# A change to a kernel

A Trainium2 kernel in Tile. Each change is traced through the code before it is run; then its result is given, and at the end why.

## The inputs

From the reference program:

~~~python
D_MODEL = 2048
BATCH = 1
SEQ = 256
DEPTH = 1
LRU_W = D_MODEL // 2
LRU_BLOCKS = 8
LRU_BW = LRU_W // LRU_BLOCKS
CONV_W = 4
LRU_C = 8.0
ATT_DV = 128
ATT_DQK = ATT_DV // 2
ATT_HEADS = (D_MODEL - LRU_W) // ATT_DV
ATT_QK = 2 * ATT_HEADS * ATT_DQK
ATT_V = ATT_HEADS * ATT_DV
MIX_W = LRU_W + ATT_V
IN_W = 2 * LRU_W + 2 * ATT_QK + ATT_V
Q_BLOCK = 128
REL_BUCKETS = 32
REL_MAX_DIST = 128
FFN_HIDDEN = int(math.ceil(8 * D_MODEL / 3 / 256)) * 256
PLE_DIM = 256
LN_EPS = 1e-5
ALPHA = (2 * DEPTH) ** 0.25
BETA = (8 * DEPTH) ** -0.25
kernel_name = "hymba_rglru_diffattn_deepnorm_ple"
_first_inputs = setup_inputs
_narrow_inputs = setup_inputs
~~~

The reference program's inputs, by name, type and shape:

~~~text
x: float32 [1, 256, 2048]
p: float32 [1, 1, 256, 256]
w_in: float32 [1, 2048, 5120]
conv_w: float32 [1, 4, 1024]
conv_b: float32 [1, 1024]
lru_wa: float32 [1, 8, 128, 128]
lru_ba: float32 [1, 8, 128]
lru_wx: float32 [1, 8, 128, 128]
lru_bx: float32 [1, 8, 128]
lru_lambda: float32 [1, 1024]
diff_lq1: float32 [1, 64]
diff_lk1: float32 [1, 64]
diff_lq2: float32 [1, 64]
diff_lk2: float32 [1, 64]
diff_subln_g: float32 [1, 128]
rel_bias: float32 [32, 8]
w_out: float32 [1, 2048, 2048]
ln1_g: float32 [1, 2048]
ln1_b: float32 [1, 2048]
w_ffn_gate: float32 [1, 2048, 5632]
w_ffn_up: float32 [1, 2048, 5632]
w_ffn_down: float32 [1, 5632, 2048]
ln2_g: float32 [1, 2048]
ln2_b: float32 [1, 2048]
w_ple_gate: float32 [1, 2048, 2048]
b_ple_gate: float32 [1, 2048]
w_ple_proj: float32 [1, 256, 2048]
ln3_g: float32 [1, 2048]
ln3_b: float32 [1, 2048]
~~~

## The kernel

This version passes the check below. Parts that the changes do not touch are left out, as marked.

~~~python
import math
from contextlib import ExitStack
import numpy as np
import concourse.bass as bass
import concourse.tile as tile
from concourse import mybir
from concourse._compat import with_exitstack
from concourse.masks import make_identity
F32 = mybir.dt.float32
F32R = mybir.dt.float32r
BF16 = mybir.dt.bfloat16
AF = mybir.ActivationFunctionType
ALU = mybir.AluOpType
AX = mybir.AxisListType
PSUM = bass.MemoryType.PSUM
DRAM = bass.MemoryType.DRAM
P = 128
D = 2048
S = 256
KT = D // P
NB = 8
H = 8
FH = 5632
FT = FH // P
PLE = 256
EPS = 1e-5
ALPHA = 2 ** 0.25
LAM_INIT = 0.8 - 0.6 * math.exp(0.0)
SUB_SCALE = 1.0 - LAM_INIT
NBUCKET = 32
MAXDIST = 128
NEG = -1e37
FPARTS = ((0, 16), (16, 16), (32, 12))
RW = 384
WARM = 8
XCHUNKS = ((0, 1), (1, 1), (2, 2), (4, 2), (6, 2), (8, 2), (10, 2), (12, 2), (14, 2))
FIRST = 3
BUFS = 3
NORM1 = ("H s0 H", "u00 u01", "z00", "z01 H", "t01 t00 s1 x02", "l00", "v10 l01 x11 H u10 t02",
         "y02 z10 H", "u03 v01 t11 z03 L L l02 t03", "v11 u13 l03 z13 L", "t10 y11 v12 v00", "u12 z12",
         "l10 t12 l11 v13 L t13 l12", "L H l13 v03", "v02 L", "H", "P", "r02 r11 E")
NORM2 = ("s0 H", "", "u00 x01 z00 H", "t00 L t01 u02", "y01 x03 l00 H z02", "t02", "s1 l01",
         "L x10 L l02 H L", "x12 u11 t10", "y10 z11 l10", "t12 t11", "l11 y12 H u13 z13",
         "l12 t03 y03 r10", "H P", "l03 L t13 l13", "r01", "L r12 r03")
NSM = 32 + 8 * 4 + 1 + 64
PAIRS = KT // 2
SEVEN = 3
class Stream:
    def __init__(self, nc, pool, srcs, after_load, sevens, by_dma):
        self.by_dma = by_dma
        self.nc, self.pool, self.srcs, self.after_load = nc, pool, srcs, after_load
        self.sevens = sevens
        self.order = [(n, j) for n in range(len(srcs)) for j in range(4 if n in sevens else 2)]
        self.place = {key: i for i, key in enumerate(self.order)}
        self.sums, self.sums_pool = {}, None
        self.loaded = self.released = self.his = self.los = 0
        self.freed = self.seen = 0
        self.w32, self.parts, self.jobs, self.spare = {}, {}, [], []
        self.unit = 0
        self.held = False
    def split(self, hi, lo, src):
        self.nc.scalar.copy(hi, src)
        self.nc.vector.tensor_tensor(lo, src, hi.bitcast(F32), ALU.subtract)
    def new_load(self, w=None):
        w = w if w is not None else self.pool.tile([P, 2048], F32, tag="w32", name="w32", bufs=BUFS)
        self.w32[self.loaded] = w
        self.loaded += 1
        return w
    def new_half(self):
        i = self.his
        if len(self.order) - i <= len(self.spare):
            wh, wl = self.spare[len(self.order) - i - 1]
        else:
            wh = self.pool.tile([P, 1024], F32R, tag="wh", name="wh", bufs=2 * BUFS)
            wl = self.pool.tile([P, 1024], F32R, tag="wl", name="wl", bufs=2 * BUFS)
        self.parts[self.order[i]] = wh, wl
        self.his += 1
        return wh, wl
    def load(self):
        while self.loaded < min(max(self.released, FIRST) + BUFS, len(self.srcs)):
            n = self.loaded
            w = self.new_load()
            if isinstance(self.srcs[n], tuple):
                for i, src in enumerate(self.srcs[n]):
                    dst = w[:, i * 1024:(i + 1) * 1024].rearrange("p (f c) -> p f c", f=4)
                    self.nc.sync.dma_start(dst, src)
            else:
                for c in (slice(0, 1024), slice(1024, 2048)) if n == FIRST else (slice(0, 2048),):
                    self.nc.sync.dma_start(w[:, c], self.srcs[n][:, c])
            if n in self.after_load:
                self.after_load[n]()
    def blocks(self, n):
        return self.w32[n].rearrange("p (g f k c) -> p g f k c", g=2, f=4, k=2)
    def source(self, i):
        n, j = self.order[i]
        if n in self.sevens and j:
            if j == 1:
                return self.blocks(n)[:, 1, :, 1, :], 512
            return self.sums[n][:, (j - 2) * 1024:(j - 1) * 1024], 1024
        return self.w32[n][:, j * 1024:j * 1024 + 1024], 1024
    def shaped(self, t, src, cols):
        return t[:, :cols].rearrange("p (f c) -> p f c", f=4) if cols == 512 else t
    def add_up(self, n, j):
        add = lambda out, a, b: self.nc.vector.tensor_tensor(out, a, b, ALU.add)
        b = self.blocks(n)
        if j == 0:
            self.sums[n] = self.sums_pool.tile([P, 2048], F32, tag="T", name="sums", bufs=2)
        t = self.sums[n].rearrange("p (i f c) -> p i f c", i=4, f=4)
        if j == 0:
            w = self.w32[n]
            diagonal = bass.AP(w.tensor, w.offset, [w.ap[0], [1024 + P, 2], [2 * P, 4], [1, P]])
            add(t[:, 0:2], diagonal, b[:, 1, :, 0, :].unsqueeze(1).broadcast_to([P, 2, 4, P]))
        else:
            t1, t2, t4 = t[:, 0], t[:, 2], t[:, 3]
            add(t2, t1, b[:, 1, :, 1, :])
            add(t4, t2, b[:, 0, :, 1, :])
    def prepare_lo(self):
        n, j = self.order[self.los]
        wh, wl = self.parts[n, j]
        src, cols = self.source(self.los)
        if (n, j) not in self.by_dma:
            wh, wl = (self.shaped(t, src, cols) for t in (wh, wl))
            self.nc.vector.tensor_tensor(wl, src, wh.bitcast(F32), ALU.subtract)
        self.released += j == 1
        self.los += 1
        self.load()
    def prepare_hi(self):
        n, j = self.order[self.his]
        src, cols = self.source(self.his)
        wh, wl = self.new_half()
        self.nc.scalar.copy(self.shaped(wh, src, cols), src)
        if (n, j) in self.by_dma:
            self.nc.scalar.mul(wl, wh.bitcast(F32), -1.0)
            self.nc.gpsimd.dma_start(wl, src, accum_op=ALU.add)
        if n in self.sevens and j < 2:
            self.add_up(n, j)
    def room(self):
        spare = len(self.spare) if len(self.order) - self.his <= len(self.spare) else 0
        return self.his < min(self.seen + 2 * BUFS + spare, len(self.order)) and self.order[self.his][0] < self.loaded
    def prepare(self):
        if self.los < self.his:
            self.prepare_lo()
        self.load()
        if self.room():
            self.prepare_hi()
    def tick(self, prepare=True):
        for job in list(self.jobs):
            job[0] -= 1
            if job[0] <= 0:
                try:
                    job[0] = next(job[1]) or 1
                except StopIteration:
                    self.jobs.remove(job)
        if prepare and not self.held:
            self.prepare()
        self.seen = self.freed
    def start(self, job, wait=1):
        self.jobs.append([wait, job])
    def half(self, n, j):
        i = self.place[n, j]
        while i >= 2 * FIRST and self.los <= i:
            self.prepare()
        return self.parts[n, j]
    def free(self, n=1):
        self.freed += n
    def take(self, n=1):
        self.unit += n
        return self.unit - n
@with_exitstack
def tile_hybrid_layer(ctx: ExitStack, tc: tile.TileContext, t: dict):
    nc = tc.nc
    const = ctx.enter_context(tc.tile_pool(name="const", bufs=1))
    dram = ctx.enter_context(tc.tile_pool(name="dram", bufs=1, space=DRAM))
    wp = ctx.enter_context(tc.tile_pool(name="wp", bufs=1))
    act = ctx.enter_context(tc.tile_pool(name="act", bufs=1))
    pm = ctx.enter_context(tc.tile_pool(name="pm", bufs=4, space=PSUM))
    pa = ctx.enter_context(tc.tile_pool(name="pa", bufs=1, space=PSUM))
    OUT01 = [(blk, kq) for kq in (0, 2, 1, 3) for blk in range(2)]
    srcs = [t["w_a"][b] for b in range(NB)]
    srcs += [t["w_v"][blk, kq] for blk in range(2) for kq in range(4)]
    for h in range(H):
        srcs += [t["w_a"][i + h] for i in (16, 24, 8)]
    srcs += [t["w_out"][blk, kq] for blk, kq in OUT01]
    srcs += [t["w_out"][blk, kq] for blk in (2, 3) for kq in range(4)]
    srcs += [t["w_pp"][u] for u in range(2)]
    sevens, by_dma = set(), set()
    for f0, nf in FPARTS:
        for f in range(f0, f0 + nf, 4):
            sevens.update(range(len(srcs) + PAIRS - SEVEN, len(srcs) + PAIRS))
            by_dma.update((len(srcs) + m, 1) for m in range(PAIRS - SEVEN - 3, PAIRS - SEVEN))
            srcs += [tuple(t[w][f:f + 4, :, 2 * P * j:2 * P * (j + 1)].rearrange("f p c -> p f c")
                           for w in ("w_gate", "w_up")) for j in range(PAIRS)]
        srcs += [t["w_down"][f0 // 4 + kq, blk] for kq in range(nf // 4) for blk in range(2)]
        srcs += [t["w_down"][f0 // 4 + kq, blk] for blk in range(2, 4) for kq in range(nf // 4)]
    srcs += [t["w_pg"][blk, kq] for blk in range(4) for kq in range(4)]
    after_load = {}
    st = Stream(nc, wp, srcs, after_load, sevens, by_dma)
    def bank(name):
        return pm.tile([P, 512], F32, tag="mm", name=name)
    def aux(name):
        return pa.tile([P, 512], F32, tag="aux", name=name, bufs=2)
    def feature_rows(ps, n, xhl, k0, k1):
        for k in range(k0, k1):
            wh, wl = st.half(n, k // 8)
            c = slice((k % 8) * P, (k % 8 + 1) * P)
            nc.tensor.matmul(ps, wh[:, c], xhl[:, k, :], start=(k == 0), stop=False)
            nc.tensor.matmul(ps[:, :S], wl[:, c], xhl[:, k, :S], start=False, stop=(k == KT - 1))
    def feature_major(xhl, name, units=1):
        n = st.take(units)
        pss = [bank(name) for _ in range(units)]
        for q in range(4):
            for u, ps in enumerate(pss):
                feature_rows(ps, n + u, xhl, 4 * q, 4 * q + 4)
                st.free(q % 2)
                st.tick()
        return pss if units > 1 else pss[0]
    def gather(out, ps):
        nc.scalar.copy(out, ps[:, S:])
        yield
        nc.vector.tensor_tensor(out, ps[:, :S], out, ALU.add)
    def token_rows(ps, n, ahl, i, k, h, first, last, cols=slice(0, 512)):
        wh, wl = st.half(n, i // 2)
        c = slice((i % 2) * 512 + cols.start, (i % 2) * 512 + cols.stop)
        ah = ahl[:, k, h * P:(h + 1) * P]
        al = ahl[:, k, S + h * P:S + (h + 1) * P]
        nc.tensor.matmul(ps, ah, wh[:, c], start=first, stop=False)
        nc.tensor.matmul(ps, ah, wl[:, c], start=False, stop=False)
        nc.tensor.matmul(ps, al, wh[:, c], start=False, stop=last)
    def token_major(ps, ahl, kq, first, last):
        n = st.take()
        for i in range(4):
            for h in range(2):
                token_rows(ps[h], n, ahl, i, 4 * kq + i, h, first and i == 0, last and i == 3)
            st.free(i % 2)
            st.tick()
    def token_halves(ps, ahl, kqs, first, last, then=None):
        n = st.take(len(kqs))
        for h in range(2):
            for u, kq in enumerate(kqs):
                for i in range(4):
                    f = first and u == 0 and i == 0
                    e = last and u == len(kqs) - 1 and i == 3
                    token_rows(ps[h], n + u, ahl, i, 4 * kq + i, h, f, e)
                    if i % 2:
                        st.free(h)
                        st.tick()
            if h == 0 and then is not None:
                next(then)
                st.start(then)
    mixer = ExitStack()
    mx = mixer.enter_context(tc.tile_pool(name="mx", bufs=1))
    zero = const.tile([P, 512], BF16, name="zero")
    nc.vector.memset(zero, 0.0)
    wps = bank("wps")
    for i in range(WARM):
        nc.tensor.matmul(wps, zero[:, :P], zero, start=True, stop=True)
    small = const.tile([P, NSM], F32, name="small")
    lq = const.tile([P, 4, 64], F32, name="lq")
    oh = mx.tile([NBUCKET, RW], F32, tag="sc", name="oh", bufs=2)
    rb = mx.tile([NBUCKET, H], F32, name="rb")
    conv_w = small[:, 0:32].rearrange("p (b t) -> p b t", t=4)
    conv_b, lru_ba, lru_bx, lru_lam = (small[:, 32 + 8 * i:40 + 8 * i] for i in range(4))
    ln_cols = {n: small[:, 33 + 32 * n:65 + 32 * n].rearrange("p (a k) -> p a k", k=KT) for n in (1, 2)}
    ident = const.tile([P, P], F32, name="ident")
    make_identity(nc, ident)
    neghalf = const.tile([P, 2], F32, name="neghalf")
    nc.gpsimd.memset(neghalf, -0.5)
    tiny = const.tile([P, 1], F32, name="tiny")
    nc.gpsimd.memset(tiny, 2.0 ** -100)
    xhl = act.tile([P, KT, 2 * S], F32R, tag="B", name="xhl")
    xs = [mx.tile([P, 8, S], F32, tag=g, name="xs") for g in ("xc", "ga")]
    wg = []
    def load_gates():
        wg.append(mx.tile([P, NB, 2 * P], F32, tag="bt", name="wg"))
        nc.sync.dma_start(wg[0], t["lru_w"])
    def load_small():
        nc.sync.dma_start(small, t["small"])
        nc.sync.dma_start(lq, t["lqk"].partition_broadcast(P))
        nc.sync.dma_start(oh, t["onehot"])
        nc.sync.dma_start(rb, t["rel_bias"])
    after_load[FIRST] = load_small
    after_load[FIRST + 2] = load_gates
    w0 = act.tile([P, FIRST, 2048], F32, tag="A", name="w0")
# ... lines 284 to 290 left out
    st.load()
    first = [bank("xr") for _ in range(FIRST)]
    n0 = st.take(FIRST)
    for (k0, n), x in zip(XCHUNKS, x8):
        ks = slice(k0, k0 + n)
        st.split(xhl[:, ks, :S], xhl[:, ks, S:], x)
        for u in range(FIRST):
# ... lines 298 to 300 left out
            st.split(wh[:, cw], wl[:, cw], w32[u][:, c])
        for u, ps in enumerate(first):
            feature_rows(ps, n0 + u, xhl, k0, k0 + n)
            if (k0 + n) % 8 == 0:
                st.free()
            if k0 + n > 8:
                st.tick(prepare=False)
    st.los = 2 * FIRST
    st.released = FIRST
    g08 = const.tile([P, 1], F32, name="g08")
    sp = const.tile([P, 8, NB], F32, name="sp")
    sp4, spm8 = sp[:, 5, :], sp[:, 6, :]
    lt = const.tile([P, 2, 64], F32, name="lt")
    ls = const.tile([P, 4], F32, name="ls")
    neglam = ls[:, 3:4]
    def small_values():
# ... lines 317 to 322 left out
        yield
        nc.vector.tensor_scalar(g08, small[:, 64:65], SUB_SCALE, None, ALU.mult)
        nc.vector.tensor_tensor(ls[:, 2:3], ls[:, 1:2], ls[:, 0:1], ALU.subtract)
        nc.vector.tensor_scalar(neglam, ls[:, 2:3], LAM_INIT, None, ALU.subtract)
        nc.vector.tensor_scalar(s, e, 2.0, None, ALU.add)
        nc.vector.reciprocal(s, s)
        yield
        nc.vector.tensor_tensor(s, s, e, ALU.mult)
        nc.vector.tensor_tensor(s2, s, s, ALU.mult)
        nc.vector.tensor_scalar(pz, s2, 1.0 / 17, None, ALU.mult)
        for d in (15, 13, 11, 9, 7, 5, 3):
            if d in (13, 9, 5):
# ... lines 335 to 340 left out
        yield
        nc.vector.tensor_scalar(sp4, q, 4.0, None, ALU.mult)
        nc.vector.tensor_scalar(spm8, q, -8.0, None, ALU.mult)
    st.start(small_values(), 2)
    rv = mx.tile([H, RW], F32, tag="sc", name="rv", bufs=2)
    rd = dram.tile([H, P, RW], F32, name="rd")
    rd1 = dram.tile([H, RW], F32, name="rd1")
    def relative_bias():
        rps = aux("rps")
        nc.tensor.matmul(rps[:H, :RW], rb, oh, start=True, stop=True)
        yield
        nc.vector.tensor_copy(rv[:, :S], rps[:H, :S])
        nc.vector.memset(rv[:, S:], NEG)
        nc.gpsimd.dma_start(rd1, rv)
        nc.gpsimd.dma_start(rd, rd1.unsqueeze(1).broadcast_to([H, P, RW]))
    xc = mx.tile([P, NB, S], F32, tag="xc", name="xc")
    ga = mx.tile([P, NB, S], F32, tag="ga", name="ga")
    th = mx.tile([P, NB, S], F32, name="th")
    def lru_gates():
        whl = act.tile([P, 2, NB, 2 * P], F32R, tag="A", name="whl")
        for b in range(NB):
# ... lines 362 to 368 left out
            yhl = mx.tile([P, 2, S], F32R, tag="yhl", name="yhl", bufs=2)
# ... lines 370 to 375 left out
    def lru_gate(b, y, yhl, whl):
# ... lines 377 to 384 left out
        gx = mx.tile([P, S], F32, tag="gl", name="gx", bufs=2)
# ... lines 386 to 415 left out
    v = mx.tile([P, 2, H * P], F32, name="v")
    def keep_values(blk, ps):
        for h in range(2):
            nc.scalar.copy(v[:, h, blk * 512:(blk + 1) * 512], ps[h])
            yield
    bt = None
    for blk in range(2):
        ps = [bank("vps") for _ in range(2)]
        for kq in range(4):
# ... lines 425 to 427 left out
            if blk == 1 and kq == 0:
                bt = mx.tile([P, H, S], F32, tag="bt", name="bt")
                nc.gpsimd.dma_start(bt, bass.AP(rd.tensor, 127, [[RW - 1, P], [P * RW, H], [1, S]]))
        st.start(keep_values(blk, ps))
    mhl = act.tile([P, KT, 2 * S], F32R, tag="A", name="mhl")
    def lru_out(b, ps):
        yg = mx.tile([P, S], F32, tag="yg", name="yg", bufs=2)
        yield from gather(yg, ps)
        yield
        g = mx.tile([P, S], F32, tag="gl", name="gl", bufs=2)
# ... lines 438 to 450 left out
    SEG = ((0, 0, P), (1, P, S))
    khl = mx.tile([P, 2, 2, S], F32R, name="khl")
# ... lines 453 to 456 left out
    def attention(h, qps, kps):
        qT = mx.tile([P, S], F32, tag="qT", name="qT")
        qhl = mx.tile([P, 2, S], F32R, tag="yhl", name="qhl", bufs=2)
# ... lines 460 to 465 left out
        kT = mx.tile([P, S], F32, tag="kT", name="kT")
# ... lines 467 to 475 left out
        sps = pa.tile([P, 2, 512], F32, tag="sc", name="sps")
# ... lines 477 to 484 left out
        sc = mx.tile([P, 2, P + S], F32, tag="sc", name="sc", bufs=2)
        sm = mx.tile([P, 3, 4], F32, tag="st", name="sm", bufs=2)
# ... lines 487 to 499 left out
        at = mx.tile([P, P + S], F32, tag="at", name="at", bufs=2)
# ... lines 501 to 511 left out
        aT = mx.tile([P, 3, P], F32, tag="aT", name="aT")
# ... lines 513 to 520 left out
        o = mx.tile([P, 2, P], F32, tag="o", name="o", bufs=2)
        rs = mx.tile([P, 2], F32, tag="rs", name="rs", bufs=2)
# ... lines 523 to 542 left out
        st.start(attention(h, qps, lambda kps=kps: kps[0]))
# ... lines 544 to 551 left out
    late = ctx.enter_context(tc.tile_pool(name="late", bufs=1))
    z = late.tile([P, 2, D], F32, name="z")
# ... lines 554 to 556 left out
    def load_gb(n):
        gb = late.tile([P, 2, D], F32, tag="gb", name="gb")
        nc.gpsimd.dma_start(gb[:, 0, :], t[f"ln{n}_g"].partition_broadcast(P))
        nc.gpsimd.dma_start(gb[:, 1, :], t[f"ln{n}_b"].partition_broadcast(P))
        return gb[:, 0, :], gb[:, 1, :]
    def tmp(name):
        return late.tile([P, 512], F32, tag="tmp", name=name, bufs=7)
    def new_stats():
        return late.tile([P, 2, 5, 6], F32, tag="stats", name="stats", bufs=2)
    def norm_scale(stats, h, n=4):
        mv = late.tile([P, 5], F32, tag="mv", name="mv", bufs=2)
        nc.vector.bn_aggr(mv[:, 0:2], stats[:, h, 0:n])
        nc.gpsimd.tensor_scalar(mv[:, 2:3], mv[:, 1:2], 1.0, EPS, ALU.mult, ALU.add)
        nc.gpsimd.tensor_tensor(mv[:, 3:4], mv[:, 2:3], neghalf[:, 0:1], ALU.pow)
        nc.gpsimd.tensor_scalar(mv[:, 4:5], mv[:, 0:1], mv[:, 3:4], -1.0, ALU.mult, ALU.mult)
        return mv[:, 0:1], mv[:, 3:4], mv[:, 4:5]
    def norm_apply(h, blks, mv, gb):
        mu, rstd, _ = mv
        us = []
        for blk in blks:
            c = slice(blk * 512, (blk + 1) * 512)
            us.append(tmp("u"))
            nc.vector.scalar_tensor_tensor(us[-1], z[:, h, c], mu, gb[0][:, c], ALU.subtract, ALU.mult)
        for blk, u in zip(blks, us):
            c = slice(blk * 512, (blk + 1) * 512)
            nc.vector.scalar_tensor_tensor(z[:, h, c], u, rstd, gb[1][:, c], ALU.mult, ALU.add)
    def residual(h, blk, ps, scale, stats=None):
        c = slice(blk * 512, (blk + 1) * 512)
        if scale:
            nc.vector.scalar_tensor_tensor(z[:, h, c], z[:, h, c], ALPHA, ps, ALU.mult, ALU.add)
        else:
            nc.vector.tensor_tensor(z[:, h, c], z[:, h, c], ps, ALU.add)
        if stats is not None:
            nc.vector.bn_stats(stats[:, h, blk, :], z[:, h, c])
    def residuals(blk, ps, scale, stats=None):
        for h in range(2):
            residual(h, blk, ps[h], scale, stats)
            yield
    def norm_to(script, xhl, pss, scale, stats, gb, cols, then=None):
        mvs, us, tps = {}, {}, {}
        st.held = True
        def step(what, h, b):
            mu, rstd, nmr = mvs.get(h, (None, None, None))
            c = slice(b * 512, (b + 1) * 512)
            ks = slice(b * 4, b * 4 + 4)
            hi, lo = (xhl[:, ks, i + h * P:i + h * P + P] for i in (0, S))
            if what == "s":
                residual(h, 3, pss[h], scale, stats)
                mvs[h] = norm_scale(stats, h)
            elif what == "u":
                us[h, b] = tmp("u")
                nc.vector.scalar_tensor_tensor(us[h, b], z[:, h, c], mu, gb[0][:, c], ALU.subtract, ALU.mult)
            elif what == "z":
                nc.vector.scalar_tensor_tensor(z[:, h, c], us[h, b], rstd, gb[1][:, c], ALU.mult, ALU.add)
            elif what == "x":
                nc.scalar.activation(z[:, h, c], z[:, h, c], AF.Identity, bias=nmr, scale=rstd)
                us[h, b] = None
            elif what == "t":
                tp = aux("tp")
                for i in range(4):
                    k = b * 4 + i
                    nc.tensor.transpose(tp[:, i * P:(i + 1) * P], z[:, h, k * P:(k + 1) * P], ident)
                tps[h, b] = tp.rearrange("p (a b) -> p a b", b=P)
                if us[h, b] is not None:
                    nc.scalar.copy(hi, tps[h, b])
            elif what == "y":
                y = tmp("y").rearrange("p (a b) -> p a b", b=P)
                for i, k in enumerate(range(b * 4, b * 4 + 4)):
                    nc.scalar.activation(y[:, i, :], tps[h, b][:, i, :], AF.Identity,
                                         bias=cols[:, 1, k:k + 1], scale=cols[:, 0, k:k + 1])
                tps[h, b] = y
                nc.scalar.copy(hi, y)
            elif what == "l":
                nc.vector.tensor_tensor(lo, tps[h, b], hi.bitcast(F32), ALU.subtract)
            elif what == "v":
                nc.scalar.copy(ev[h][:, c], inputs[b][h])
            elif what == "r":
                nc.vector.tensor_tensor(z[:, h, c], z[:, h, c], gb[0][:, c], ALU.mult)
                nc.vector.tensor_tensor(z[:, h, c], z[:, h, c], gb[1][:, c], ALU.add)
        for tick in script:
            for a in tick.split():
                if a == "H":
                    st.prepare_hi()
                elif a == "L":
                    st.prepare_lo()
                elif a == "P":
                    st.held = False
                elif a == "E":
                    for h in range(2):
                        nc.gpsimd.dma_start(evd[h], ev[h])
                else:
                    step(a[0], int(a[1]), int(a[2:] or 0))
            yield
        st.held = False
        if then is not None:
            yield from then()
    gb = load_gb(1)
    stats = new_stats()
# ... lines 655 to 657 left out
    phl = late.tile([P, 2, 2 * S], F32R, name="phl")
    p32 = tmp("p32").rearrange("p (a b) -> p a b", b=S)
    nc.gpsimd.dma_start(p32, t["pT"])
    ev = [late.tile([P, D], F32, tag="T", name="ev", bufs=2) for _ in range(2)]
    evd = dram.tile([2, P, D], F32, name="evd")
    st.sums_pool = late
# ... lines 664 to 669 left out
    def ple_unit():
        n = st.take()
        for j in range(2):
            if j == 0:
                ps = [bank("eps") for _ in range(2)]
            else:
                both = pa.tile([P, 2, 512], F32, tag="sc", name="eps")
                ps = [both[:, h, :] for h in range(2)]
            inputs.append(ps)
            for k in range(2):
                for h in range(2):
                    token_rows(ps[h], n, phl, 2 * j + k, k, h, k == 0, k == 1)
                st.free(k)
                st.tick()
    x1 = act.tile([P, KT, 2 * S], F32R, tag="B", name="x1")
    xsum = []
    def sums_of_x1():
        xsum.append(late.tile([P, SEVEN, 4, 2, P], F32R, tag="gb", name="xsum"))
        work = act.tile([P, 2 * SEVEN * 512], F32, tag="A", name="work")
        x, sums = work[:, :SEVEN * 512], work[:, SEVEN * 512:]
        ks = slice(KT - 2 * SEVEN, KT)
        nc.vector.tensor_tensor(x.rearrange("p (k s) -> p k s", s=S), x1[:, ks, :S].bitcast(F32),
                                x1[:, ks, S:].bitcast(F32), ALU.add)
        yield
        a11, a21, a12, a22 = (x.rearrange("p (m i c) -> p m i c", i=4, c=P)[:, :, i, :] for i in range(4))
        s1, s3, s2, s4 = (sums.rearrange("p (m i c) -> p m i c", i=4, c=P)[:, :, i, :] for i in range(4))
        nc.vector.tensor_tensor(s1, a22, a21, ALU.subtract)
        nc.vector.tensor_tensor(s3, a11, a21, ALU.subtract)
        yield
        nc.vector.scalar_tensor_tensor(s2, s1, -1.0, a11, ALU.mult, ALU.subtract)
        nc.vector.tensor_tensor(s4, a12, s2, ALU.add)
        yield
        sums = sums.rearrange("p (n c) -> p n c", c=P)
        hi, lo = (xsum[0].rearrange("p m i a c -> p (m i) a c")[:, :, a, :] for a in range(2))
        nc.scalar.copy(hi, sums)
        yield
        nc.vector.tensor_tensor(lo, sums, hi.bitcast(F32), ALU.subtract)
    ps = [bank("ops") for _ in range(2)]
    for kq in range(2):
        token_major(ps, mhl, kq, kq == 0, False)
    token_halves(ps, mhl, (2, 3), False, True, norm_to(NORM1, x1, ps, True, stats, gb, ln_cols[1], sums_of_x1))
    for u in range(2):
        ple_unit()
    stats = new_stats()
    def product(ps, a, w, first, last):
        out = ps.rearrange("p (f c) -> p f c", c=P)
        nc.tensor.matmul(out, a[0], w[0], start=first, stop=False)
        nc.tensor.matmul(out, a[0], w[1], start=False, stop=False)
        nc.tensor.matmul(out, a[1], w[0], start=False, stop=last)
    def operand(n, j, i):
        parts = st.half(n, j)
        if n in st.sevens and j:
            return [w[:, i * 512:(i + 1) * 512].rearrange("p (f c) -> p f c", c=P) for w in parts]
        return [w.rearrange("p (f k c) -> p f k c", f=4, k=2)[:, :, i, :] for w in parts]
    def gate_up(hT, i0):
        n0 = st.take(PAIRS)
        q = [[bank("gu") for _ in range(2)] for _ in range(2)]
        for m in range(PAIRS - SEVEN):
            for g in range(2):
                for h in range(2):
                    for i in range(2):
                        k = 2 * m + i
                        a = [x1[:, k, o + h * P:o + (h + 1) * P] for o in (0, S)]
                        product(q[h][g], a, operand(n0 + m, g, i), m + i == 0,
                                g * h * i == 1 and m == PAIRS - SEVEN - 1)
                    st.free(h)
                    st.tick()
        pp = [aux("p1"), aux("p6")]
        both = pa.tile([P, 2, 512], F32, tag="sc", name="p57")
        p1, p6, p5, p7 = pp[0], pp[1], both[:, 0, :], both[:, 1, :]
        for m in range(PAIRS - SEVEN, PAIRS):
            n, first, last = n0 + m, m == PAIRS - SEVEN, m == PAIRS - 1
            def x(h, i):
                return [x1[:, 2 * m + i, o + h * P:o + (h + 1) * P] for o in (0, S)]
            def sx(i):
                return [xsum[0][:, m - PAIRS + SEVEN, i, a, :] for a in range(2)]
            product(q[0][0], x(0, 1), operand(n, 0, 1), False, last)
            product(p1, x(0, 0), operand(n, 0, 0), first, last)
            if last:
                if hT is None:
                    hT = act.tile([P, KT, 2 * S], F32R, tag="A", name="hT")
                st.start(finish(hT, i0, q, p1, p6, p5, p7))
            st.free()
            st.tick()
            product(q[0][1], sx(3), operand(n, 1, 0), False, last)
            st.free()
            product(p5, sx(0), operand(n, 2, 0), first, last)
            st.tick()
            product(p7, sx(1), operand(n, 2, 1), first, last)
            st.free()
            product(q[1][0], x(1, 1), operand(n, 3, 1), False, last)
            st.tick()
            product(p6, sx(2), operand(n, 3, 0), first, last)
            st.free()
            st.tick()
        return hT
    def finish(hT, i0, q, p1, p6, p5, p7):
        add = lambda out, a, b, op=ALU.add: nc.vector.tensor_tensor(out, a, b, op)
        yield
        g0 = tmp("g0")
        nc.scalar.copy(g0, q[0][0])
        yield
        u0, u1 = tmp("u0"), tmp("u1")
        nc.scalar.copy(u0, q[0][1])
        add(g0, p1, g0)
        nc.scalar.copy(u1, q[1][1])
        yield
        g1, u2, u3 = tmp("g1"), tmp("u2"), tmp("u3")
        nc.scalar.copy(g1, q[1][0])
        nc.scalar.copy(u2, p6)
        yield
        add(u2, p1, u2)
        nc.scalar.activation(g0, g0, AF.Silu)
        yield
        add(u3, p7, u2)
        yield
        add(u2, p5, u2)
        add(g1, g1, u3)
        yield
        add(u3, p5, u3)
        nc.scalar.activation(g1, g1, AF.Silu)
        yield
        add(u0, u0, u2, ALU.subtract)
        yield
        add(u1, u1, u3, ALU.subtract)
        add(g0, g0, u0, ALU.mult)
        yield
        add(g1, g1, u1, ALU.mult)
        yield 3
        for h, g in enumerate((g0, g1)):
            tp = aux("tp")
            for i in range(4):
                nc.tensor.transpose(tp[:, i * P:(i + 1) * P], g[:, i * P:(i + 1) * P], ident)
            yield
            tp = tp.rearrange("p (a b) -> p a b", b=P)
            hi, lo = (hT[:, i0:i0 + 4, o + h * P:o + (h + 1) * P] for o in (0, S))
            nc.scalar.copy(hi, tp)
            yield
            nc.vector.tensor_tensor(lo, tp, hi.bitcast(F32), ALU.subtract)
    for part, (f0, nf) in enumerate(FPARTS):
        hT = None
        for i0 in range(0, nf, 4):
            hT = gate_up(hT, i0)
        nq = nf // 4
        end = part == len(FPARTS) - 1
        if end:
            gb = load_gb(2)
        two = [[bank("dps") for _ in range(2)] for _ in range(2)]
        for kq in range(nq):
            for blk in range(2):
                token_major(two[blk], hT, kq, kq == 0, kq == nq - 1)
        for blk in range(4):
            if blk < 2:
                st.start(residuals(blk, two[blk], part == 0, stats if end else None), 1 + 2 * blk)
                continue
            ps = [bank("dps") for _ in range(2)]
            if end and blk == 3:
                x2 = act.tile([P, KT, 2 * S], F32R, tag="B", name="x2")
                token_major(ps, hT, 0, True, False)
                token_halves(ps, hT, (1, 2), False, True, norm_to(NORM2, x2, ps, False, stats, gb, ln_cols[2]))
                continue
            for kq in range(nq):
                token_major(ps, hT, kq, kq == 0, kq == nq - 1)
            st.start(residuals(blk, ps, part == 0, stats if end else None))
    ev = [late.tile([P, D], F32, tag="T", name="ev", bufs=2) for _ in range(2)]
    for h in range(2):
        nc.gpsimd.dma_start(ev[h], evd[h])
    stats3 = new_stats()
    spare = act.tile([P, 2, 2, 1024], F32R, tag="A", name="spare")
    st.spare = [(spare[:, j, 0, :], spare[:, j, 1, :]) for j in range(2)]
    def load_pb(blk):
        pb = tmp("pb")
        nc.gpsimd.dma_start(pb, t["b_ple"][blk * 512:(blk + 1) * 512].partition_broadcast(P))
        return pb
    def gated(h, blk, ps, pb, cols=slice(0, 512), stat=None):
        c = slice(blk * 512 + cols.start, blk * 512 + cols.stop)
        n = cols.stop - cols.start
        g = tmp("pg")[:, :n]
        nc.vector.tensor_tensor(g, ps[:, :n], pb[:, cols], ALU.add)
        nc.scalar.activation(g, g, AF.Sigmoid)
        yield
        nc.vector.tensor_tensor(g, g, ev[h][:, c], ALU.mult)
        nc.vector.scalar_tensor_tensor(z[:, h, c], z[:, h, c], ALPHA, g, ALU.mult, ALU.add)
        nc.vector.bn_stats(stats3[:, h, blk if stat is None else stat, :], z[:, h, c])
    def both_gated(blk, ps, pb):
        for h in range(2):
            yield from gated(h, blk, ps[h], pb)
    pb = load_pb(0)
    ps = [bank("gps") for _ in range(2)]
# ... lines 859 to 871 left out
    n = st.take(4)
    def last_rows(u, h, i, p=None):
        if h == 0:
            token_rows(ps0, n + u, x2, i, 4 * u + i, 0, u + i == 0, u * 4 + i == 15)
        else:
            token_rows(ps1[p][:, :S], n + u, x2, i, 4 * u + i, 1, u + i == 0, u * 4 + i == 15,
                       slice(p * S, (p + 1) * S))
    def store(h, blk):
        c = slice(blk * 512, (blk + 1) * 512)
        nc.sync.dma_start(t["out"][h * P:(h + 1) * P, c], z[:, h, c])
    def finish_first():
        yield from gated(0, 3, ps0, pb)
        mv = norm_scale(stats3, 0)
        for blk in (0, 2):
            yield
            norm_apply(0, (blk, blk + 1), mv, gb3)
            store(0, blk)
            store(0, blk + 1)
    for u in range(4):
        for i in range(4):
            last_rows(u, 0, i)
            if i % 2:
                st.tick()
    st.start(finish_first())
    for p in range(2):
        for u in range(4):
            for i in range(4):
                last_rows(u, 1, i, p)
            st.tick()
        st.start(gated(1, 3, ps1[p], pb, slice(p * S, (p + 1) * S), 3 + p))
    while st.jobs:
        st.tick()
    mv = norm_scale(stats3, 1, 5)
    for blk in (0, 2):
# ... lines 906 to 908 left out
def _buckets():
    half = NBUCKET // 2
    b = []
    for n in range(S):
        if n < half:
            b.append(n)
        else:
            big = half + int(math.log(n / half) / math.log(MAXDIST / half) * (NBUCKET - half) + 1e-9)
            b.append(min(big, NBUCKET - 1))
    return b
def _onehot():
    oh = np.zeros((NBUCKET, RW), np.float32)
    for n, b in enumerate(_buckets()):
        oh[b, 255 - n] = 1.0
    return oh
def _stationary(w):
    f = w.shape[1] // P
    return w.reshape(KT, P, f, P).transpose(2, 1, 0, 3).reshape(f, P, KT * P)
def _moving(w):
    r, c = w.shape[0] // 512, w.shape[1] // 512
    return w.reshape(r, 4, P, c, 512).transpose(3, 0, 2, 1, 4).reshape(c, r, P, 2048)
def _channels(a):
    a = a.reshape(-1, NB, P)
    return a.transpose(2, 1, 0).reshape(P, -1)
def _layout(i):
    f = {k: np.asarray(v) for k, v in i.items()}
    x = f["x"][0]
    w_in = f["w_in"][0]
    a = {}
    a["xT"] = x.T.reshape(KT, P, S).transpose(1, 0, 2)
    a["x"] = x.reshape(2, P, D).transpose(1, 0, 2)
    a["pT"] = f["p"][0, 0].T.reshape(2, P, S).transpose(1, 0, 2)
    a["w_a"] = _stationary(w_in[:, :4096])
    a["w_v"] = _moving(w_in[:, 4096:])
    a["w_out"] = _moving(f["w_out"][0])
    a["w_gate"] = _stationary(f["w_ffn_gate"][0])
    a["w_up"] = _stationary(f["w_ffn_up"][0])
    a["w_down"] = _moving(f["w_ffn_down"][0]).transpose(1, 0, 2, 3)
    a["w_pg"] = _moving(f["w_ple_gate"][0])
    a["w_pp"] = f["w_ple_proj"][0].reshape(2, P, 2, 2, 512).transpose(2, 1, 3, 0, 4).reshape(2, P, 2048)
    a["small"] = np.concatenate(
        [_channels(f["conv_w"][0]), _channels(f["conv_b"][0]), f["lru_ba"][0].T, f["lru_bx"][0].T,
         _channels(f["lru_lambda"][0]), f["diff_subln_g"][0][:, None]]
        + [f[n][0].reshape(KT, P).T for n in ("ln1_g", "ln1_b", "ln2_g", "ln2_b")], axis=1)
    a["lru_w"] = np.concatenate([f["lru_wa"][0], f["lru_wx"][0]], axis=2).transpose(1, 0, 2)
    a["lqk"] = np.stack([f["diff_lq1"][0], f["diff_lq2"][0], f["diff_lk1"][0], f["diff_lk2"][0]])
# ... lines 955 to 959 left out
    a["b_ple"] = f["b_ple_gate"][0]
    return {k: np.ascontiguousarray(v) for k, v in a.items()}
def kernel(**inputs):
    import concourse.bacc as _bacc
    from concourse.bass_utils import run_bass_kernel_spmd as _run
    nc = _bacc.Bacc("TRN2", target_bir_lowering=False, num_devices=1)
    arrays = {f"in_{k}": v for k, v in _layout(inputs).items()}
    t = {k[3:]: nc.dram_tensor(k, v.shape, mybir.dt.from_np(v.dtype), kind="ExternalInput").ap()
         for k, v in arrays.items()}
    t["out"] = nc.dram_tensor("out_h", (S, D), F32, kind="ExternalOutput").ap()
# ... lines 970 to 975 left out
~~~

## The check

Each version is built for the chip and then run in the instruction-level simulator with its race detector on. The run must end, and the outputs must be finite and agree with the reference within bounds. A version can fail by a data race, a semaphore race, a deadlock, NaN or inf, wrong values, a read of memory that it has not written, or a refusal by the build. The simulator fills memory that was never written with NaN and refuses most reads of bytes that still belong to an earlier tile. Tile gives a tile its slot at its first write; tiles of one tag take their slots in the order in which the code first writes them, while other ready work may be reordered; a deadlock over slots is found when the kernel is built.

## Change 1, to the kernel above

~~~diff
--- before.py
+++ after.py
@@ -45,6 +45,8 @@
 NSM = 32 + 8 * 4 + 1 + 64
 PAIRS = KT // 2
 SEVEN = 3
+ORDER = (("S", 5), ("N", 0), ("S", 6), ("N", 1), ("S", 7), ("N", 2), ("N", 3), ("N", 4))
+ORDER0 = (("N", 0), ("N", 1), ("S", 5), ("N", 2), ("S", 6), ("N", 3), ("N", 4), ("N", 7))
 class Stream:
     def __init__(self, nc, pool, srcs, after_load, sevens, by_dma):
         self.by_dma = by_dma
@@ -186,10 +188,13 @@
     sevens, by_dma = set(), set()
     for f0, nf in FPARTS:
         for f in range(f0, f0 + nf, 4):
-            sevens.update(range(len(srcs) + PAIRS - SEVEN, len(srcs) + PAIRS))
-            by_dma.update((len(srcs) + m, 1) for m in range(PAIRS - SEVEN - 3, PAIRS - SEVEN))
-            srcs += [tuple(t[w][f:f + 4, :, 2 * P * j:2 * P * (j + 1)].rearrange("f p c -> p f c")
-                           for w in ("w_gate", "w_up")) for j in range(PAIRS)]
+            for i, (kind, j) in enumerate(ORDER if f else ORDER0):
+                if kind == "S":
+                    sevens.add(len(srcs))
+                elif f and i in (1, 3):
+                    by_dma.update(((len(srcs), 0), (len(srcs), 1)))
+                srcs.append(tuple(t[w][f:f + 4, :, 2 * P * j:2 * P * (j + 1)].rearrange("f p c -> p f c")
+                                  for w in ("w_gate", "w_up")))
         srcs += [t["w_down"][f0 // 4 + kq, blk] for kq in range(nf // 4) for blk in range(2)]
         srcs += [t["w_down"][f0 // 4 + kq, blk] for blk in range(2, 4) for kq in range(nf // 4)]
     srcs += [t["w_pg"][blk, kq] for blk in range(4) for kq in range(4)]
@@ -721,85 +726,92 @@
         if n in st.sevens and j:
             return [w[:, i * 512:(i + 1) * 512].rearrange("p (f c) -> p f c", c=P) for w in parts]
         return [w.rearrange("p (f k c) -> p f k c", f=4, k=2)[:, :, i, :] for w in parts]
-    def gate_up(hT, i0):
+    def gate_up(i0, order, before):
         n0 = st.take(PAIRS)
         q = [[bank("gu") for _ in range(2)] for _ in range(2)]
-        for m in range(PAIRS - SEVEN):
-            for g in range(2):
-                for h in range(2):
-                    for i in range(2):
-                        k = 2 * m + i
-                        a = [x1[:, k, o + h * P:o + (h + 1) * P] for o in (0, S)]
-                        product(q[h][g], a, operand(n0 + m, g, i), m + i == 0,
-                                g * h * i == 1 and m == PAIRS - SEVEN - 1)
-                    st.free(h)
-                    st.tick()
         pp = [aux("p1"), aux("p6")]
         both = pa.tile([P, 2, 512], F32, tag="sc", name="p57")
         p1, p6, p5, p7 = pp[0], pp[1], both[:, 0, :], both[:, 1, :]
-        for m in range(PAIRS - SEVEN, PAIRS):
-            n, first, last = n0 + m, m == PAIRS - SEVEN, m == PAIRS - 1
+        kinds = [kind for kind, _ in order]
+        first_s, last_s = kinds.index("S"), PAIRS - 1 - kinds[::-1].index("S")
+        sums = {}
+        for pos, (kind, m) in enumerate(order):
+            n, first, last = n0 + pos, pos == first_s, pos == last_s
+            if kind == "N":
+                for g in range(2):
+                    for h in range(2):
+                        for i in range(2):
+                            a = [x1[:, 2 * m + i, o + h * P:o + (h + 1) * P] for o in (0, S)]
+                            product(q[h][g], a, operand(n, g, i), pos + i == 0 or (pos == 1 and first_s == 0 and
+                                    (h, g) == (1, 1) and i == 0), pos == PAIRS - 1 and i == 1)
+                        if pos == PAIRS - 1 and g + h == 0:
+                            st.start(combine(q, sums))
+                        st.free(h)
+                        st.tick()
+                continue
             def x(h, i):
                 return [x1[:, 2 * m + i, o + h * P:o + (h + 1) * P] for o in (0, S)]
             def sx(i):
                 return [xsum[0][:, m - PAIRS + SEVEN, i, a, :] for a in range(2)]
-            product(q[0][0], x(0, 1), operand(n, 0, 1), False, last)
+            product(q[0][0], x(0, 1), operand(n, 0, 1), pos == 0, False)
             product(p1, x(0, 0), operand(n, 0, 0), first, last)
-            if last:
-                if hT is None:
-                    hT = act.tile([P, KT, 2 * S], F32R, tag="A", name="hT")
-                st.start(finish(hT, i0, q, p1, p6, p5, p7))
             st.free()
             st.tick()
-            product(q[0][1], sx(3), operand(n, 1, 0), False, last)
+            product(q[0][1], sx(3), operand(n, 1, 0), pos == 0, False)
             st.free()
             product(p5, sx(0), operand(n, 2, 0), first, last)
             st.tick()
             product(p7, sx(1), operand(n, 2, 1), first, last)
             st.free()
-            product(q[1][0], x(1, 1), operand(n, 3, 1), False, last)
+            product(q[1][0], x(1, 1), operand(n, 3, 1), pos == 0, False)
             st.tick()
             product(p6, sx(2), operand(n, 3, 0), first, last)
+            if last:
+                st.start(add_products(sums, p1, p6, p5, p7, before))
             st.free()
             st.tick()
-        return hT
-    def finish(hT, i0, q, p1, p6, p5, p7):
-        add = lambda out, a, b, op=ALU.add: nc.vector.tensor_tensor(out, a, b, op)
-        yield
-        g0 = tmp("g0")
+        return lambda hT: transposed(hT, i0, sums)
+    def add(out, a, b, op=ALU.add):
+        nc.vector.tensor_tensor(out, a, b, op)
+    def add_products(sums, p1, p6, p5, p7, before):
+        c1, u2, u3, u4 = (sums.setdefault(i, tmp(i)) for i in ("c1", "u2", "u3", "u4"))
+        nc.scalar.copy(c1, p1)
+        yield
+        add(u2, p6, c1)
+        yield
+        add(u3, p7, u2)
+        yield
+        add(u2, p5, u2)
+        yield
+        add(u4, p5, u3)
+        if before is not None:
+            yield 2
+            yield from before
+    def combine(q, sums):
+        g0, g1, u0 = (sums.setdefault(i, tmp(i)) for i in ("g0", "g1", "u0"))
+        u1 = sums["u4"]
         nc.scalar.copy(g0, q[0][0])
         yield
-        u0, u1 = tmp("u0"), tmp("u1")
+        nc.scalar.copy(g1, q[1][0])
+        add(g0, g0, sums["c1"])
+        yield
         nc.scalar.copy(u0, q[0][1])
-        add(g0, p1, g0)
-        nc.scalar.copy(u1, q[1][1])
-        yield
-        g1, u2, u3 = tmp("g1"), tmp("u2"), tmp("u3")
-        nc.scalar.copy(g1, q[1][0])
-        nc.scalar.copy(u2, p6)
-        yield
-        add(u2, p1, u2)
+        add(g1, g1, sums["u3"])
+        yield
+        add(u1, q[1][1], u1, ALU.subtract)
         nc.scalar.activation(g0, g0, AF.Silu)
         yield
-        add(u3, p7, u2)
-        yield
-        add(u2, p5, u2)
-        add(g1, g1, u3)
-        yield
-        add(u3, p5, u3)
+        add(u0, u0, sums["u2"], ALU.subtract)
         nc.scalar.activation(g1, g1, AF.Silu)
         yield
-        add(u0, u0, u2, ALU.subtract)
-        yield
-        add(u1, u1, u3, ALU.subtract)
         add(g0, g0, u0, ALU.mult)
         yield
         add(g1, g1, u1, ALU.mult)
-        yield 3
-        for h, g in enumerate((g0, g1)):
+    def transposed(hT, i0, sums):
+        for h, g in enumerate(("g0", "g1")):
             tp = aux("tp")
             for i in range(4):
-                nc.tensor.transpose(tp[:, i * P:(i + 1) * P], g[:, i * P:(i + 1) * P], ident)
+                nc.tensor.transpose(tp[:, i * P:(i + 1) * P], sums[g][:, i * P:(i + 1) * P], ident)
             yield
             tp = tp.rearrange("p (a b) -> p a b", b=P)
             hi, lo = (hT[:, i0:i0 + 4, o + h * P:o + (h + 1) * P] for o in (0, S))
@@ -807,9 +819,12 @@
             yield
             nc.vector.tensor_tensor(lo, tp, hi.bitcast(F32), ALU.subtract)
     for part, (f0, nf) in enumerate(FPARTS):
-        hT = None
+        before = None
         for i0 in range(0, nf, 4):
-            hT = gate_up(hT, i0)
+            if i0 == 4:
+                hT = act.tile([P, KT, 2 * S], F32R, tag="A", name="hT")
+            before = gate_up(i0, ORDER if f0 + i0 else ORDER0, before and before(hT))
+        st.start(before(hT), 6)
         nq = nf // 4
         end = part == len(FPARTS) - 1
         if end:
~~~

### Trace

1. The diff, hunk by hunk.
   - `ORDER` and `ORDER0` list eight (kind, pair) entries per block of four feature tiles. `ORDER0` serves the first block only (f = 0).
   - The source list now follows those lists. `sevens` gets the stream index of each "S" entry, and `by_dma` both halves of entries 1 and 3 when f > 0.
   - `gate_up` walks the order, mixing N and S pairs. It touches four "mm" banks (`q`), two "aux" banks and the "sc" tile (`p57`), `x1` and `xsum`.
   - `finish` becomes `add_products`, `combine` and `transposed`, with seven "tmp" tiles per block: c1, u2, u3, u4, g0, g1, u0.
   - The part loop creates `hT` (tag "A") at i0 = 4, hands the previous block's transposes to the next `gate_up`, and starts the last one with wait 6.

2. Source list against consumption. Eight entries per block are appended in order and `n = n0 + pos`, with `n0 = st.take(PAIRS)`. So index and position agree, and "S" entries have four halves in `self.order` because `sevens` is filled before `Stream` is built. `operand(n, 2, 1)` and `operand(n, 3, 1)` name halves that exist.

3. Do the start flags still open each `q` group once? In `ORDER`, pos 0 is S: `product(q[0][0], ..., pos == 0, False)`, likewise `q[0][1]` and `q[1][0]`. `q[1][1]` is untouched by S and opens at pos 1, i = 0, by `(pos == 1 and first_s == 0 and (h, g) == (1, 1) and i == 0)`. In `ORDER0`, pos 0 is N, and `pos + i == 0` opens all four; first_s = 2 disables the other clause. The Trainium skill's PSUM page says a first-flag matmul clears the written bits of the whole bank over the quadrants it writes; each `q` has its own bank, so no group hurts another. Stops fall at pos 7, i = 1, for all four. `p1`, `p5`, `p6`, `p7` open at first_s and close at last_s.

4. Is each `q` bank read only after its last matmul is issued? `combine` starts at pos 7, (g, h) = (0, 0), just before that tick. Tick 1 reads `q[0][0]`, tick 2 `q[1][0]` after (0, 1), tick 3 `q[0][1]`, tick 4 `q[1][1]`. Each matches the product finished just before.

5. Operands: `add(u2, p6, c1)`, `add(u3, p7, u2)`, `add(u2, p5, u2)`, `add(u4, p5, u3)` and `add(u1, q[1][1], u1, ALU.subtract)` have one PSUM input each, all on the vector engine. The PSUM page allows at most one, so they are legal.

6. "tmp" slots: can seven be exceeded? The next block first writes c1, u2, u3 and u4 while the old g0 and g1 await `transposed`: six. In `ORDER`, last_s is pos 4, so c1 is written at pos 4's last tick, u4 four ticks later, and after `yield 2` the transposes begin six ticks after c1. They end about four ticks later, inside the twelve ticks of pos 5 to 7. The old g0 and g1 are then free before new g0, g1 and u0 come at pos 7. Room holds.

7. "aux" slots: p1 and p6 are read by c1 and u2 in the first two ticks of `add_products`, before any `tp`. Both `tp` tiles are read before the next block's p1. That order can be met.

8. Now the moved reads. `sx(i)` reads `xsum[0]`, which `sums_of_x1` writes, run as `then` of `norm_to(NORM1, ...)`. In the old code the first S came at pair 5; in `ORDER0` it comes at pos 2. Is `xsum` written by then? The ticks can be counted.
   - `NORM1` has 18 entries. Entry 1 runs at `next(then)`, after the h = 0 pass of `token_halves`.
   - The h = 1 pass has two units of two ticks: entries 2 to 5. Entry 5 holds `s1`, which needs `ps[1]` complete, and it falls exactly on the last of these ticks, so the count is sound.
   - Each `ple_unit`, as its printed loops show, ticks 2 x 2 = 4 times; two calls give entries 6 to 13. Entry 13 holds `v13`, which needs the fourth `inputs` pair, finished just then. The count agrees again.

9. Continuing in the first `gate_up`, i0 = 0, `ORDER0`.
   - pos 0, N, pair 0: four ticks, entries 14, 15, 16, 17. Reads of `x1` at k = 0, 1 for h = 0 follow l00 (entry 6), and for h = 1 follow l10 (entry 13).
   - pos 1, N, pair 1: four ticks. The first runs entry 18. The second leaves the script loop and enters `sums_of_x1`: `xsum.append(...)` and the add into `x`. The third writes s1 and s3. The fourth writes s2 and s4.
   - pos 2, S, pair 5: `product(q[0][0], x(0, 1), ...)` and `product(p1, x(0, 0), ...)`, then `st.free()` and one `st.tick()`. That tick runs `nc.scalar.copy(hi, sums)` and yields.
   - Next in code order is `product(q[0][1], sx(3), operand(n, 1, 0), pos == 0, False)`.

10. Which bytes does that product need? `sx(3)` returns `xsum[0][:, 0, 3, a, :]` for a = 0 and 1. `product` issues `nc.tensor.matmul(out, a[1], w[0], ...)`, reading a = 1, the low part. The low part is written by `nc.vector.tensor_tensor(lo, sums, hi.bitcast(F32), ALU.subtract)`, the step after the `yield` following the hi copy, so one tick later. The next tick comes only after `product(p5, sx(0), ...)`, which also reads a = 1.

11. Could anything advance the job in between? `operand` calls `st.half`, whose loop calls `self.prepare()`; that does not step `self.jobs`. Only `tick` does. `st.free()` merely counts. So two products are traced ahead of the write to `lo`. Tile derives dependencies in traced order, so the later write becomes a write-after-read and cannot precede these matmuls.

12. What lies in those bytes? `xsum` takes tag "gb", one buffer, whose earlier tile held the layer-norm gain and bias. `hi` is the a = 0 stride only, so a = 1 of `xsum` has no writer before the read; the bytes were last the `gb` tile's.

13. Could a slot deadlock at build come earlier? The seven "H" entries of `NORM1` may reach S5's first half by entry 16, whose `add_up` first writes a "T" tile while `ev` is still held until "E" in entry 18. "E" depends only on the copies into `ev`, the last traced in entry 15, so it is ready without that add, and, as a DMA on `nc.gpsimd` and not on the vector engine, it may pass it. `hT` in "A" follows `work`, whose last use is the lo write at pos 2. The last transposes (wait 6, about ten ticks) finish before `token_major` reaches the last kq: 16 ticks in for the shortest part. No cycle appears.

14. Weighing: the flags, banks, slots and engine operands close. The read of the low half of `xsum` at `ORDER0` pos 2 is one tick early on every schedule. The forecast is a refused read of bytes that `xsum` has not written, ahead of any comparison of values.

Verdict before the run: it reads memory that it has not written, or goes out of bounds (chance of passing: 4 in 100).

### Result

The version read memory that it had not written, or went out of bounds.

~~~text
RuntimeError: Attempt to read data for sbuf tensor xsum_3544 (id: 463) accessed memory that's potentially conflicting with
  - gb_2924 (line 563, id: 379)
~~~

## Trying a fix

Steps 9 to 12 found this fault: `xsum_3544` is the `xsum` tile, and `gb_2924` (line 563) the earlier "gb" tile whose bytes remain in its low half. A repair must trace the `lo` write before `sx(3)`; dropping the last `yield` in `sums_of_x1` does so and keeps `ORDER0`.

~~~diff
--- before.py
+++ after.py
@@ -708,5 +708,4 @@
         hi, lo = (xsum[0].rearrange("p m i a c -> p (m i) a c")[:, :, a, :] for a in range(2))
         nc.scalar.copy(hi, sums)
-        yield
         nc.vector.tensor_tensor(lo, sums, hi.bitcast(F32), ALU.subtract)
     ps = [bank("ops") for _ in range(2)]
~~~

The first tick of position 2 now traces both halves of `xsum`, just before `sx(3)` is first used, so Tile makes those matmuls wait for them. The `lo` write needs only `sums` and `hi`, so it adds no cycle over slots, and no tile is added. The margin is zero ticks, but the count is fixed. What remains is a second fault in the new order that the refused read hid; the flags, the sums in `add_products` and the last transposes recount cleanly. Chance of passing: 88 in 100.

The patched version passed the check.

The run confirms that tracing the `lo` write in the tick of the `hi` copy gives the `sx(3)` product a written operand, and that the rest of change 1 passes the simulator; the patched version was not run on a chip. The patch cures the fault and keeps both orders. It gives up the tick between `hi` and `lo`. Dropping an earlier `yield` in `sums_of_x1`, or moving the first S pair later in `ORDER0`, would by the same count also trace the `lo` write in time.

## Why change 1 failed

The deciding rule comes from the code and the message: a read traced before its write gets no dependency on it and finds the former tile's bytes.

Before the change, five N pairs of four ticks each came first, so both halves of `xsum` had been traced long before the first S pair read them. `ORDER0` left two such pairs.

On a chip (not run) the code has the matmuls take old layer-norm bytes as low parts, giving wrong sums.

The trace in hindsight. The forecast was right, by the real cause; steps 9 to 12 decided it and hold. Step 13's doubt about a slot deadlock is settled, since the failing version was built and reached a read of `xsum`, and the patched version ran to the end; its "may reach S5's first half by entry 16" stayed a guess. The slot questions of steps 6 and 7 are settled in the same way. Steps 3 and 4 were left open by the failing run, which stopped first; the patched version, with the same `gate_up`, passed the check and showed no fault in them. Step 8's count is borne out by the order of `s1` and `v13`. The trace named no second fault, and the patched version showed none.

To carry over. When a reordered schedule moves a consumer ahead of work done by a generator that advances once per tick, count the ticks up to the first read and compare with the tick that issues each write, high and low halves separately.
